# A change to a kernel

A Trainium2 kernel in raw Bass. Each change is traced through the code before it is run; then its result is given, and at the end why.

## The inputs

From the reference program:

~~~python
D_MODEL = 2048
BATCH = 1
SEQ = 256
DEPTH = 1
CHUNK = 64
EPS = 1e-6
ATTN_HEADS = 16
ATTN_KV_HEADS = 2
ATTN_HEAD_DIM = 64
ATTN_GROUP = ATTN_HEADS // ATTN_KV_HEADS
ATTN_WIDTH = ATTN_HEADS * ATTN_HEAD_DIM
ATTN_KV_WIDTH = ATTN_KV_HEADS * ATTN_HEAD_DIM
WINDOW = 128
WINDOW_CHUNKS = WINDOW // CHUNK
HG_WIDTH = D_MODEL - ATTN_WIDTH
HG_EXPAND = 128
HG_HEADS = HG_WIDTH // HG_EXPAND
HG_KEY_DIM = HG_EXPAND
HG_VAL_DIM = HG_WIDTH // HG_HEADS
HG_KEY_WIDTH = HG_HEADS * HG_KEY_DIM
D_MIX = ATTN_WIDTH + HG_WIDTH
D_FF = 5632
CONV_WIDTH = 3
SPLIT_SIZES = (ATTN_WIDTH, ATTN_KV_WIDTH, ATTN_KV_WIDTH, HG_KEY_WIDTH, HG_KEY_WIDTH, HG_WIDTH, HG_WIDTH)
SPLIT_POINTS = tuple(int(s) for s in np.cumsum(SPLIT_SIZES)[:-1])
D_IN_PROJ = int(sum(SPLIT_SIZES))
kernel_name = "hybrid_swa_hgrn2_convffn"
_drawn_inputs = setup_inputs
def setup_inputs(seed: int = 0) -> dict:
    key = jax.random.key(seed)
    ks = jax.random.split(key, 16)
    nrm = jax.random.normal
    return {
        "x": nrm(ks[0], (BATCH, SEQ, D_MODEL), jnp.float32),
        "attn_norm": 1.0 + 0.02 * nrm(ks[1], (DEPTH, D_MODEL), jnp.float32),
        "w_in": nrm(ks[2], (DEPTH, D_MODEL, D_IN_PROJ), jnp.float32) * D_MODEL ** -0.5,
        "q_norm": 1.0 + 0.02 * nrm(ks[3], (DEPTH, ATTN_HEAD_DIM), jnp.float32),
        "k_norm": 1.0 + 0.02 * nrm(ks[4], (DEPTH, ATTN_HEAD_DIM), jnp.float32),
        "attn_sinks": 0.5 * nrm(ks[5], (DEPTH, ATTN_HEADS), jnp.float32),
        "hg_lb_logits": 0.5 * nrm(ks[6], (DEPTH + 1, HG_KEY_WIDTH), jnp.float32),
        "hg_norm": 1.0 + 0.02 * nrm(ks[7], (DEPTH, HG_VAL_DIM), jnp.float32),
        "w_out": nrm(ks[8], (DEPTH, D_MIX, D_MODEL), jnp.float32) * D_MIX ** -0.5,
        "ffn_norm": 1.0 + 0.02 * nrm(ks[9], (DEPTH, D_MODEL), jnp.float32),
        "w_ffn_up": nrm(ks[10], (DEPTH, D_MODEL, 2 * D_FF), jnp.float32) * D_MODEL ** -0.5,
        "ffn_conv_w": nrm(ks[11], (DEPTH, CONV_WIDTH, 2 * D_FF), jnp.float32) * CONV_WIDTH ** -0.5,
        "ffn_conv_b": 0.01 * nrm(ks[12], (DEPTH, 2 * D_FF), jnp.float32),
        "w_ffn_down": nrm(ks[13], (DEPTH, D_FF, D_MODEL), jnp.float32) * D_FF ** -0.5,
    }
def setup_inputs(seed=0):
    import zlib
    import numpy as np
    out = dict(_drawn_inputs(seed))
    spreads = {}
    factors = {'attn_norm': 3.967,
     'q_norm': 8.0,
     'k_norm': 8.0,
     'attn_sinks': 8.0,
     'hg_norm': 6.236,
     'ffn_norm': 11.593,
     'ffn_conv_b': 24.499}
    for name, (base, spread) in spreads.items():
        noise = np.random.default_rng([zlib.crc32(name.encode()), seed]).standard_normal(out[name].shape)
        drawn = base * np.exp(spread * noise) if base else spread * noise
        out[name] = __import__('jax').numpy.asarray(drawn.astype(out[name].dtype))
    for name, factor in factors.items():
        out[name] = (out[name] * factor).astype(out[name].dtype)
    return out
~~~

## The kernel

This version passes the check below. Parts that the changes do not touch are left out, as marked.

~~~python
import concourse.bass as bass
from concourse import mybir
from contextlib import ExitStack
F32 = mybir.dt.float32
F32R = mybir.dt.float32r
I32 = mybir.dt.int32
ACT = mybir.ActivationFunctionType
ALU = mybir.AluOpType
AX = mybir.AxisListType.X
P = 128
D_MODEL, SEQ, CHUNK = 2048, 256, 64
EPS = 1e-6
HEADS, KV_HEADS, HEAD_DIM = 16, 2, 64
HG_HEADS, HG_DIM = 8, 128
D_FF, CONV = 5632, 3
KT = D_MODEL // P
KT_FF = D_FF // P
# ... lines 18 to 22 left out
GC = 256
# ... lines 24 to 34 left out
NARROW = 32
NL = len(LEVELS)
HALF = P // 2
UP_GROUPS = D_FF // GC
OUT_GROUPS = D_MODEL // GT
COLUMN_TILES = [slice(0, HALF), slice(HALF, P)]
NARROW_TILES = [slice(k, k + NARROW) for k in range(0, P, NARROW)]
CHUNKS = KT // 4
Q_F0 = 1 + Q_GROUPS
QUADS_OUT = KT // 8
Q_OUT = Q_F0 + 4 * PAIRS
Q_UP = Q_OUT + QUADS_OUT * OUT_GROUPS
# ... lines 47 to 66 stand in the diff
            turn += 1
# ... lines 68 to 74 stand in the diff
G_DOWN = G_UP + 2 * UP_GROUPS
KEYS = 2 * P
PENALTIES = 12
FAR = -1e34
ROW = P * 4
EXP_MAX = 2.0 ** 62
FORGET_MIN = 2.0 ** -63
def hybrid_layer(nc, x, attn_norm, w_in, q_norm, k_norm, sinks, lb_logits, hg_norm, w_out,
                 ffn_norm, w_up, conv_w, conv_b, w_down, out):
    ctx = ExitStack()
    with ctx:
        def sb(name, shape, dt=F32):
            return ctx.enter_context(nc.sbuf_tensor(name, shape, dt))
        def sem(name):
            return ctx.enter_context(nc.semaphore(name))
# ... lines 90 to 135 left out
        def sb_at(place, name, shape, dt=F32):
            size = 4
            for n in shape[1:]:
                size *= n
            start = place[0]
            place[0] += size
            place[0] += -place[0] % ROW
            assert place[0] <= place[1], name
            return nc.alloc_sbuf_tensor_at(name, shape, dt, offset=start)
        early = region("early_region", 18 * ROW)
        place = list(early)
# ... lines 147 to 150 left out
        small = region("small_region", 8448)
        place = list(small)
# ... lines 153 to 156 left out
        place = list(small)
        U = sb_at(place, "U", [P, 2, SEQ + 2])
        C = sb_at(place, "C", [P, 2, 2, SEQ])
        large = region("large_region", KT_FF * 2 * SEQ * 4)
        place = list(large)
        mix = sb_at(place, "mix", [P, KT, 2 * SEQ], F32R)
        FE = sb_at(place, "FE", [P, 2, SEQ])
        setup_place = list(place)
# ... lines 165 to 172 left out
        shared = list(place)
# ... lines 174 to 180 left out
        ahead_of_e = list(place)
        E = sb_at(place, "E", [P, NL + 1, 2, 2 * SEQ // 2])
        penalty = sb_at(ahead_of_e, "penalty", [P, PENALTIES, KEYS])
        place = list(setup_place)
# ... lines 185 to 189 left out
        PR = sb_at(place, "PR", [P, 4, KEYS])
        top = sb_at(place, "top", [P, 4, TT])
        place = list(setup_place)
        PT = sb_at(place, "PT", [P, 2, 2, 2, 2, P])
        exp_sink = sb("exp_sink", [P, 2, TT, 4])
        den = sb("den", [P, 2, TT, 4])
        place = list(shared)
        squares = sb_at(place, "squares", [P, TT, D_MODEL])
        place = list(large)
        gated = sb_at(place, "gated", [P, KT_FF, 2 * SEQ], F32R)
        place = list(early)
        s_tiles = [(sb_at(place, f"s_hi{n}", [P, 3, P], F32R), sb_at(place, f"s_lo{n}", [P, 3, P], F32R))
# ... lines 202 to 209 stand in the diff
        def raw_and_lo(name, first, n):
            return sb_blocks(name, first, n), sb_blocks(name + "_lo", first, n, F32R)
        slots = [raw_and_lo("slot0", 0, 7), raw_and_lo("slot1", 7, 7), raw_and_lo("slot2", 32, 7)]
        slot3 = [raw_and_lo("slot3a", 14, 2), raw_and_lo("slot3b", 30, 2)]
        hi_slots = [sb_blocks("hi_slot0", 16, 7, F32R), sb_blocks("hi_slot1", 23, 7, F32R)]
        partial = sb_blocks("partial", 39, 1)[:, 0, :]
        u_sums = nc.dram_tensor("u_sums", (SEVENS * 2 * P, 2 * GT), F32)
        u_sums_v = u_sums.ap().rearrange("(n j p) (c m) -> n j p c m", j=2, p=P, m=GT)
        parked = nc.dram_tensor("x2_parked", (SEQ, D_MODEL), F32)
        parked_v = parked.ap().rearrange("(t p) n -> p t n", p=P)
        bank = [ctx.enter_context(nc.psum_tensor(f"bank{i}", [P, 512], F32)) for i in range(8)]
        loaded = [sem(f"loaded{i}") for i in range(RING)]
# ... lines 222 to 257 left out
            sem("forget_scaled"), sem("forget_made"), sem("log_made"), sem("k_made"), sem("sum_made"))
        exponents_made, decays_made, silu_q, q_scaled, silu_g = (
            sem("exponents_made"), sem("decays_made"), sem("silu_q"), sem("q_scaled"), sem("silu_g"))
        centre_made = sem("centre_made")
        halves_copied, halves_added = sem("halves_copied"), sem("halves_added")
        v_made, levels_made, st_written, st_turn, st_made, negated = (
            sem("v_made"), sem("levels_made"), sem("st_written"), sem("st_turn"), sem("st_made"),
            sem("negated"))
        o_made, o_squared, o_ln, o_rs = sem("o_made"), sem("o_squared"), sem("o_ln"), sem("o_rs")
        o_gated, o_turned, hg_hi, hg_lo = sem("o_gated"), sem("o_turned"), sem("hg_hi"), sem("hg_lo")
        u_cleared, tap2, tap1, tap0 = sem("u_cleared"), sem("tap2"), sem("tap1"), sem("tap0")
        silu_a, ab_made, gated_hi, gated_lo = (
# ... lines 270 to 277 stand in the diff
            sem("partial_copied"), sem("partial_step"), sem("q5_added"), sem("merged"))
        banks_merged = sem("banks_merged")
        bank_done, out_added = sem("bank_done"), sem("out_added")
        stored = sem("stored")
        w_in_v = w_in.rearrange("(k p) n -> p k n", p=P)
        w_ig_v = w_in[:, COL_HI:COL_HG + HG_HEADS * HG_DIM].rearrange("(k p) (a n) -> p k a n", p=P, a=2)
        w_out_v = w_out.rearrange("(k p) n -> p k n", p=P)
        w_up_v = w_up.rearrange("(k p) n -> p k n", p=P)
        w_down_v = w_down.rearrange("(k p) n -> p k n", p=P)
        x_v = x.rearrange("(t p) n -> p t n", p=P)
        out_v = out.rearrange("(t p) n -> p t n", p=P)
        def pair_of(group):
# ... lines 290 to 307 left out
        OF_I, OF_G = slice(0, GC), slice(GC, 2 * GC)
        CROSS, WITHIN = slice(P, 2 * P), 2 * P
        def loads_until(quad):
            if isinstance(quad, int):
                return quad + 1 + sum(q <= quad for q in IG_QUADS)
            return quad + 1 + len(IG_QUADS)
        def level_columns(l):
            return l // 4, (l % 4) * P
        def q_of(pair, at):
            return pair * QUADRUPLES + at
        def is_seven(pair, at):
            return PATTERNS[pair][at] == "S"
        def seven_of(pair, at):
            return pair * SEVENS + SEVEN_AT[pair].index(at)
        def pieces_of(q):
# ... lines 323 to 338 stand in the diff
            return slots[SLOT_OF[q]][as_lo][:, blocks_of(q, piece), :]
        def raw_of(q, piece):
            return slot_of(q, piece, 0)
        def lo_slot(q, piece):
# ... lines 343 to 354 stand in the diff
        def bank_c(pair, t, b):
            return sums_of[pair][2 * t + b]
        def bank_p1(pair):
            return sums_of[1 - pair][0]
        def bank_q5(pair):
            return sums_of[1 - pair][1]
        def bank_p6(pair):
            return sums_of[1 - pair][2]
        def bank_p7(pair):
            return sums_of[1 - pair][3]
        def out_columns(pair, b):
# ... lines 366 to 372 stand in the diff
        AS_MERGED = [(1, 0), (0, 0), (0, 1), (1, 1)]
        LAST_BANKS = [(b, t) for b in range(2) for t in range(TT)]
        def halves(ap, width):
            v = ap.rearrange("p (n two w) -> p n two w", two=2, w=width)
            return v[:, :, 0, :], v[:, :, 1, :]
        block = ctx.enter_context(nc.Block())
        @block.sync
        def _(sp):
            def load_unit(quad, i, view, row, rows_n, col, cols_n):
                sp.wait_ge(units_split, quad * RING + i + 1)
                sp.dma_start(raw[:, i, :].rearrange("p (k n) -> p k n", k=rows_n),
# ... lines 384 to 387 left out
            for t in range(TT):
                sp.dma_start(xt[:, t, :], x_v[:, t, :]).then_inc(x_loaded[t], 16)
            load_channels(0, w_in_v, COL_KV)
            sp.dma_start(rows[LB:LB + 2 * HG_HEADS, 0, :], lb_logits.rearrange("l (h c) -> (l h) c", c=P))\
                .then_inc(small_loaded, 16)
            for i in range(2):
                c = slice(i * HEAD_DIM, (i + 1) * HEAD_DIM)
                sp.dma_start(rows[Q_GAIN:Q_GAIN + 1, 0, c], q_norm).then_inc(small_loaded, 16)
                sp.dma_start(rows[K_GAIN:K_GAIN + 1, 0, c], k_norm).then_inc(small_loaded, 16)
            sp.dma_start(rows[HG_GAIN:HG_GAIN + 1, 0, :], hg_norm).then_inc(small_loaded, 16)
            sp.dma_start(rows[0:N_CONV, 1, :], conv_b.rearrange("a (r c) -> (a r) c", c=P))\
                .then_inc(conv_loaded, 16)
            for tap in range(CONV):
                sp.dma_start(rows[0:N_CONV, 2 + tap, :],
                             conv_w[tap:tap + 1, :].rearrange("a (r c) -> (a r) c", c=P))\
                    .then_inc(conv_loaded, 16)
            sp.dma_start(sink[:, :], sinks.broadcast_to([P, HEADS])).then_inc(conv_loaded, 16)
            with sp.Fori(0, Q_GROUPS) as g:
                load_channels(g + 1, w_in_v, g * GC + COL_Q)
            def load_i_and_g(quad, j):
                for u in range(2 * RING):
                    q, i = quad + u // RING, u % RING
                    sp.wait_ge(units_split, q * RING + i + 1)
                    for k in range(2):
                        sp.dma_start(raw[:, i, k * GT:(k + 1) * GT].rearrange("p (a n) -> p a n", a=2),
                                     w_ig_v[:, 2 * u + k, :, bass.ds(j * GC, GC)]).then_inc(loaded[i], 16)
            load_channels(Q_F0, w_in_v, COL_HF)
            load_channels(Q_F0 + 1, w_in_v, COL_HQ)
            with sp.Fori(0, PAIRS - 1) as j:
                load_i_and_g(j * 4 + Q_F0 + 2, j)
                load_channels(j * 4 + Q_F0 + 4, w_in_v, j * GC + COL_HF + GC)
                load_channels(j * 4 + Q_F0 + 5, w_in_v, j * GC + COL_HQ + GC)
            load_i_and_g(Q_OUT - 2, PAIRS - 1)
            with sp.Fori(0, OUT_GROUPS) as n:
                for c in range(QUADS_OUT):
                    for i in range(RING):
                        load_unit(n * QUADS_OUT + Q_OUT + c, i, w_out_v, 8 * c + 2 * i, 2, n * GT, GT)
# ... lines 425 to 436 stand in the diff
                    unit = piece_number(q, piece)
                    sp.wait_ge(units_split, unit + 1)
# ... lines 439 to 454 stand in the diff
                wait_for_slot(q, "b")
                sp.dma_start(raw_of(q, "b")[:, 0:2, :].rearrange("p b m -> p (b m)"),
                             w_down_v[:, 2 * n + 1, out_both(pair)]).then_inc(b_loaded, 16)
                sp.dma_start(raw_of(q, "b")[:, 2, :], u_sums_v[n, 0, :, pair, :]).then_inc(b_loaded, 16)
            def load_four(pair, at):
                q = q_of(pair, at)
                for r, piece in enumerate("ab"):
# ... lines 462 to 468 stand in the diff
            sp.wait_ge(sums_added, 16 * 2 * SEVENS)
            for pair in range(COLUMN_PAIRS):
                for at in range(QUADRUPLES):
                    if q_of(pair, at) < OLD_RING:
                        continue
                    if is_seven(pair, at):
# ... lines 475 to 484 stand in the diff
            pool.sem_inc(units_used, RING)
            pool.sem_inc(groups_evacuated, BANK_PAIRS)
            for s in (st_made, ab_made):
                pool.sem_inc(s, FREE)
            pool.memset(ident[:, :], 0.0).then_inc(setup_step, 1)
            pool.wait_ge(setup_step, 1)
            pool.affine_select(out=ident[:, :], in_=ident[:, :], compare_op=ALU.not_equal, fill=1.0,
                               base=0, pattern=[[-1, P]], channel_multiplier=1).then_inc(ident_made, 1)
            pool.memset(eps[:, :], EPS)
            pool.memset(level_mask[:, :, :, :], 1.0).then_inc(setup_step, 1)
            pool.memset(block_mask[:, :, :], 1.0).then_inc(setup_step, 1)
# ... lines 496 to 498 left out
            def keep_where_positive(ap, base, pattern, channel_multiplier):
                return pool.affine_select(out=ap, in_=ap, compare_op=ALU.is_ge, fill=0.0, base=base,
                                          pattern=pattern, channel_multiplier=channel_multiplier)
            pool.wait_ge(setup_step, 4)
            pool.memset(tile_start[:, :].rearrange("p (n w) -> p n w", w=P)[:, :, 0:1], 0.0)
            for l, w in enumerate(MASKED_LEVELS):
# ... lines 505 to 509 left out
            for l, w in enumerate(MASKED_LEVELS):
# ... lines 511 to 527 left out
            def wait_for_step(step):
                pool.wait_ge(units_used, (Q_F0 + 3) * RING + step * SUM_STEP[0] // SUM_STEP[1] + RING)
            def column_block(tile, c):
                return w_down_v[:, tile, :].rearrange("p (pair c m) -> p pair c m", c=2, m=GT)[:, :, c, :]
            for n in range(SEVENS):
# ... lines 533 to 542 left out
        def _(act):
# ... lines 544 to 571 left out
            def first_squares(t, half):
                c = slice(half * (D_MODEL // 2), (half + 1) * (D_MODEL // 2))
# ... lines 574 to 776 left out
            def second_norm(n):
                act.wait_ge(groups_evacuated, G_OUT + n + 1 + BANK_PAIRS)
                c = slice(n * GT, (n + 1) * GT)
# ... lines 780 to 804 left out
            def last_tap(n, ab, g):
                act.wait_ge(groups_evacuated, n + BANK_PAIRS + G_UP + 1)
                for c in range(2):
                    col = g * 2 + ab * (N_CONV // 2) + c
                    act.activation(C[:, ab, c, :], U[:, c, 2:SEQ + 2], ACT.Identity,
                                   scale=cols[:, bass.ds(col + conv_col(2), 1)],
                                   bias=cols[:, bass.ds(col + C_BIAS, 1)]).then_inc(tap2, 1)
            def a_work(g, quad):
# ... lines 813 to 817 left out
                a = C[:, 0, :, :].rearrange("p c t -> p (c t)")
                act.activation(a, a, ACT.Silu).then_inc(silu_a, 1)
                for i in range(2, RING):
                    make_hi(quad, i)
            def b_work(g, quad):
                make_hi(quad, 0)
                last_tap(g * 2 + 1, 1, g)
                make_hi(quad, 1)
                make_hi(quad, 2)
                act.wait_ge(ab_made, g + 1 + FREE)
                act.copy(gated[:, bass.ds(g * 2, 2), 0:SEQ], C[:, 1, :, :]).then_inc(gated_hi, 1)
                make_hi(quad, 3)
            def hi_of_sums(g):
# ... lines 831 to 847 stand in the diff
                for piece in pieces_of(q):
                    if piece == "c":
                        act.wait_ge(t4_made, seven_of(pair, at) + 1)
                    else:
                        wait_for_down(act, q, piece)
                    if q == OLD_RING:
                        act.wait_ge(units_split, {"a": LAST_OLD - 3, "b": LAST_OLD - 1, "c": LAST_OLD}[piece] + 1 + RING)
                    elif q == OLD_RING + 1:
# ... lines 856 to 862 stand in the diff
            def copy_partial(pair):
                wait_until_used(act, piece_number(q_of(pair, SEVEN_AT[pair][-1]), "c"))
                act.copy(partial, bank_p1(pair)[:, :]).then_inc(partial_copied, 1)
            for pair in range(COLUMN_PAIRS):
# ... lines 867 to 873 stand in the diff
                act.wait_ge(out_added, 4 + n + 1)
                act.dma_start(out_v[:, t, out_columns(1, b)], x2[:, t, b * GT:(b + 1) * GT]).then_inc(stored, 16)
            for n, half in enumerate((FIRST_HALF, SECOND_HALF)):
                c = out_columns(1, 1)
                act.wait_ge(out_added, 8 + n)
                act.dma_start(out_v[:, 1, c.start + half.start:c.start + half.stop],
                              x2[:, 1, GT + half.start:GT + half.stop]).then_inc(stored, 16)
            act.wait_ge(stored, 16 * (1 + len(LAST_BANKS) + 1))
        @block.vector
        def _(dve):
            def make_lo(quad, i):
# ... lines 885 to 896 left out
            def second_lo_round(k, t, n, out_b):
                dve.wait_ge(h_hi, n + 1)
                for i in range(4):
                    col = X_GAIN[1] + 4 * k + i
                    tokens = slice(t * P, (t + 1) * P)
# ... lines 902 to 938 left out
            for h in range(2):
                s = slice(h * HEAD_DIM, (h + 1) * HEAD_DIM)
# ... lines 941 to 958 left out
            first, second = slice(0, CHUNK), slice(CHUNK, P)
# ... lines 960 to 1013 left out
            def bias_and_max(g, pair):
# ... lines 1015 to 1017 left out
                for half in range(2):
# ... lines 1019 to 1022 left out
                    for t in range(TT):
                        k = slice(t * P, (t + 1) * P)
# ... lines 1025 to 1075 left out
            def hg_mix_lo(j):
                dve.wait_ge(hg_hi, j + 1)
                rows_of = slice(2 * j + KT // 2, 2 * j + 2 + KT // 2)
# ... lines 1079 to 1171 left out
            def gather_scores(j, h):
# ... lines 1173 to 1182 left out
                for l, w in enumerate(MASKED_LEVELS):
# ... lines 1184 to 1263 left out
            def taps(n, ab, g, quad):
                dst = U[:, :, 2:SEQ + 2]
                evacuate(G_UP + ab, n, (n + Q_UP + 1) * RING, dst)
                make_lo(quad, 0)
                for tap, before, after in ((1, tap2, tap1), (0, tap1, tap0)):
                    for c in range(2):
                        col = g * 2 + ab * (N_CONV // 2) + c + conv_col(tap)
                        dve.wait_ge(before, n * 2 + c + 1)
                        dve.scalar_tensor_tensor(C[:, ab, c, :], U[:, c, tap:tap + SEQ],
                                                 cols[:, bass.ds(col, 1)], C[:, ab, c, :],
# ... lines 1274 to 1279 left out
            def b_work(g, quad, sums_too=False):
# ... lines 1281 to 1283 left out
                a = C[:, 0, :, :].rearrange("p c t -> p (c t)")
                b = C[:, 1, :, :].rearrange("p c t -> p (c t)")
# ... lines 1286 to 1288 left out
                dve.tensor_tensor(gated[:, bass.ds(g * 2, 2), SEQ:2 * SEQ], C[:, 1, :, :],
                                  gated[:, bass.ds(g * 2, 2), 0:SEQ].bitcast(F32), ALU.subtract)\
                    .then_inc(gated_lo, 1)
# ... lines 1292 to 1294 left out
            def sums_of_activations(g):
                blocks = C[:, 1, :, :].rearrange("p c (t m) -> p (c t) m", t=TT)
                a11, a21, a12, a22 = [blocks[:, n, :] for n in range(4)]
                dve.wait_ge(gated_lo, g + 1)
# ... lines 1299 to 1305 left out
            def lo_of_sums(g):
                blocks = C[:, 1, :, :].rearrange("p c (t m) -> p (c t) m", t=TT)
                dve.wait_ge(s_rounded, g + 1)
                dve.tensor_tensor(gated[:, 2 * g, SEQ + P:2 * SEQ], blocks[:, 0, :],
                                  gated[:, 2 * g, P:2 * P].bitcast(F32), ALU.subtract)
                dve.tensor_tensor(s_tiles[g][1][:, :, :], blocks[:, 1:4, :],
                                  s_tiles[g][0][:, :, :].bitcast(F32), ALU.subtract).then_inc(s_split, 1)
            for g in range(SEVENS):
# ... lines 1314 to 1316 left out
            with dve.Fori(SEVENS, UP_GROUPS - 1) as g:
                a_work(g, g * 2 + Q_UP + 2)
                b_work(g, g * 2 + Q_UP + 3)
            a_work(UP_GROUPS - 1, Q_DOWN)
            b_work(UP_GROUPS - 1, Q_DOWN + 1)
            c0, c1 = slice(0, GT), slice(GT, 2 * GT)
            def free_the_banks(pair):
                wait_until_used(dve, piece_number(q_of(pair, SEVEN_AT[pair][-1]), "c"))
# ... lines 1325 to 1331 left out
                dve.tensor_tensor(partial_of_p7, partial, bank_p7(pair)[:, :], ALU.add).then_inc(banks_merged, 1)
            def rest_of_merge(pair):
                dve.wait_ge(banks_merged, 4 * pair + 4)
                dve.tensor_tensor(x2[:, 0, c0], x2[:, 0, c0], partial, ALU.subtract)
                dve.tensor_tensor(x2[:, 1, c1], x2[:, 1, c1], partial_of_p7, ALU.add)
                dve.tensor_tensor(x2[:, 1, c0], x2[:, 1, c0], partial_of_p7, ALU.subtract).then_inc(merged, 1)
            def split(q, piece):
                dve.wait_ge(units_hi, piece_number(q, piece) + 1)
                dve.tensor_tensor(lo_slot(q, piece), raw_of(q, piece), hi_slot(q, piece).bitcast(F32),
                                  ALU.subtract).then_inc(units_split, 1)
            def sums_of_weights(pair, at):
                q, s = q_of(pair, at), seven_of(pair, at)
# ... lines 1344 to 1352 stand in the diff
                dve.wait_ge(t2_made, s + 1)
                dve.tensor_tensor(t4, t2, b22, ALU.add).then_inc(t4_made, 1)
            def lo_of(pair, at):
                q = q_of(pair, at)
                for piece in pieces_of(q):
                    if piece == "b" and is_seven(pair, at):
# ... lines 1359 to 1364 stand in the diff
                dve.wait_ge(merged, pair + 1)
                for n, (b, t) in enumerate(LAST_BANKS):
                    c = slice(b * GT, (b + 1) * GT)
                    if n < len(LAST_BANKS) - 1 or pair == 1:
                        dve.wait_ge(bank_done, pair * (len(LAST_BANKS) - 1) + n + 1)
                    else:
                        wait_until_used(dve, piece_number(q_of(pair, QUADRUPLES - 1), "b"))
                    dve.tensor_tensor(x2[:, t, c], x2[:, t, c], bank_c(pair, t, b)[:, :], ALU.add)\
                        .then_inc(out_added, 1)
            for pair in range(COLUMN_PAIRS):
                for at in range(QUADRUPLES):
                    if q_of(pair, at) >= OLD_RING:
                        lo_of(pair, at)
# ... lines 1378 to 1385 stand in the diff
            second = slice(GT + GT // 2, 2 * GT)
            dve.tensor_tensor(x2[:, 1, second], x2[:, 1, second], last_half(1), ALU.add).then_inc(out_added, 1)
        @block.tensor
        def _(pe):
            def transpose(dst, src, n=P):
                return pe.transpose(dst, src, ident[0:n, 0:n])
            def keep_busy(times):
                for _ in range(times):
                    pe.matmul(bank[7][:, 0:P], all_mean[:, :], all_mean[:, :], start=True, stop=True)
            def turn_x(n, t):
                for i in range(2):
                    last = transpose(bank_x[n][:, i * SEQ + t * P:i * SEQ + (t + 1) * P],
# ... lines 1398 to 1409 left out
            def high(i, banks, first, final):
                for k in range(4):
                    for b in range(2):
                        c = slice(k * GC + b * P, k * GC + (b + 1) * P)
# ... lines 1414 to 1416 left out
            def low(i, banks):
                for k in range(4):
                    for b in range(2):
                        c = slice(k * GC + b * P, k * GC + (b + 1) * P)
# ... lines 1421 to 1445 left out
            def k_tile_w_in(i, tile, k, dst):
                x_hi, x_lo = hs[:, tile, 0:SEQ], hs[:, tile, SEQ:2 * SEQ]
                for b in range(2):
                    c = slice(k * GC + b * P, k * GC + (b + 1) * P)
# ... lines 1450 to 1532 left out
            def scores(g):
# ... lines 1534 to 1538 left out
                rows_of = [slice(half * HEAD_DIM, (half + 1) * HEAD_DIM) for half in range(2)]
                for pair in range(2):
                    for t in range(TT):
                        at = pair * KEYS + t * P
                        for half in range(2):
                            r = rows_of[half]
                            for c in range(2):
                                queries = slice(t * P + c * CHUNK, t * P + (c + 1) * CHUNK)
# ... lines 1547 to 1572 left out
            def times_v(g):
# ... lines 1574 to 1577 left out
                c = slice(kv * HEAD_DIM, (kv + 1) * HEAD_DIM)
# ... lines 1579 to 1582 left out
                for part in range(2):
                    q = slice(part * CHUNK, (part + 1) * CHUNK)
                    for half in range(2):
                        last = pe.matmul(o[half][:, :, 1, q], vt[:, 1 + part, c], PT[:, g % 2, 1, half, :, q],
# ... lines 1587 to 1630 left out
            def head_scores():
                for h in range(2):
                    tile = slice(h * P, (h + 1) * P)
# ... lines 1634 to 1643 left out
                for l in reversed(range(NL - 1)):
                    b, at_l = level_columns(l)
                    for h in range(2):
                        for t in range(TT):
                            token, right = h * SEQ + t * P, (h * TT + t) * HALF
                            at = at_l + t * HALF
                            for s in COLUMN_TILES if 2 * LEVELS[l] > NARROW else NARROW_TILES:
                                q = slice(s.start // 2, s.stop // 2)
# ... lines 1652 to 1673 left out
            def output(j):
                pe.wait_ge(st_made, j * 2 + 2 + FREE)
                pe.wait_ge(v_made, j + 1)
                for h in range(2):
                    v = slice(h * P, (h + 1) * P)
# ... lines 1679 to 1737 left out
            with pe.Fori(1, UP_GROUPS) as g:
                for ab in range(2):
                    pe.wait_ge(groups_evacuated, g * 2 + ab + G_UP + 1)
                    quad_channels(g * 2 + ab + Q_UP, pair_of(G_UP + ab))
# ... lines 1742 to 1745 left out
            def of_gated(tile, t):
                return (gated[:, tile, t * P:(t + 1) * P], gated[:, tile, SEQ + t * P:SEQ + (t + 1) * P])
            def hi_and_lo(q, piece, m):
                if q < OLD_RING:
                    i, c = piece_number(q, piece) % RING, slice(m * GT, (m + 1) * GT)
                    return w_hi[:, i, c], w_lo[:, i, c]
                return hi_slot(q, piece)[:, m, :], lo_slot(q, piece)[:, m, :]
            def four(pair, at):
                q = q_of(pair, at)
                for r, piece in enumerate("ab"):
                    pe.wait_ge(units_split, piece_number(q, piece) + 1 + RING)
                    for n, (b, t) in enumerate(AS_MERGED if pair == 1 and at == 0 and r == 0 else LAST_BANKS):
                        if pair == 1 and at == 0 and r == 0:
                            pe.wait_ge(banks_merged, n + 1)
                        last = three(bank_c(pair, t, b), *of_gated(2 * K_PAIR_AT[pair][at] + r, t),
# ... lines 1761 to 1765 left out
            def last_by_banks(pair):
                at = QUADRUPLES - 1
                q = q_of(pair, at)
                def add(n, r, c=slice(0, GT), dst=None, start=False):
                    b, t = LAST_BANKS[n]
                    piece = "ab"[r]
                    pe.wait_ge(units_split, piece_number(q, piece) + 1 + RING)
                    w_hi_of, w_lo_of = hi_and_lo(q, piece, b)
                    return three(bank_c(pair, t, b)[:, c] if dst is None else dst,
                                 *of_gated(2 * K_PAIR_AT[pair][at] + r, t), w_hi_of[:, c], w_lo_of[:, c],
                                 start, r == 1)
                for n in range(len(LAST_BANKS) - 1):
                    add(n, 0)
                    add(n, 1).then_inc(bank_done, 1)
                add(3, 0, FIRST_HALF)
                add(3, 1, FIRST_HALF).then_inc(bank_done, 1)
                pe.wait_ge(banks_merged, 4 * (pair + 1))
                add(3, 0, SECOND_HALF, last_half(pair), True)
                add(3, 1, SECOND_HALF, last_half(pair)).then_inc(units_used, 2)
            def seven(pair, at):
# ... lines 1786 to 1792 stand in the diff
                three(bank_p1(pair), *of_gated(2 * n, 0), *hi_and_lo(q, "a", 0), first, final)
                three(bank_p7(pair), *sum_3, *hi_and_lo(q, "a", 1), first, final).then_inc(units_used, 1)
                pe.wait_ge(units_split, piece_number(q, "b") + 1 + RING)
                three(bank_c(pair, 0, 0), *minus_sum_4, *hi_and_lo(q, "b", 0), False, False)
                three(bank_c(pair, 0, 1), *of_gated(2 * n + 1, 0), *hi_and_lo(q, "b", 1), False, False)
                three(bank_q5(pair), *sum_1, *hi_and_lo(q, "b", 2), first, final).then_inc(units_used, 1)
                pe.wait_ge(units_split, piece_number(q, "c") + 1 + RING)
                three(bank_p6(pair), *sum_2, *hi_and_lo(q, "c", 0), first, final)
                three(bank_c(pair, 1, 1), *of_gated(2 * n + 1, 1), *hi_and_lo(q, "c", 1), False, False)\
                    .then_inc(units_used, 1)
            for pair in range(COLUMN_PAIRS):
                for at in range(QUADRUPLES):
                    if pair == 0 and at == SEVEN_AT[0][0]:
                        pe.wait_ge(groups_evacuated, G_DOWN + BANK_PAIRS)
                        pe.wait_ge(s_split, SEVENS)
                    if pair == 0 and at == QUADRUPLES - 1:
                        pe.wait_ge(gated_lo, UP_GROUPS)
                    if pair == 1 and at == SEVEN_AT[1][0]:
# ... lines 1811 to 1820 left out
def kernel(**inputs):
# ... lines 1822 to 1827 left out
    for name in _INS:
# ... lines 1829 to 1832 left out
        args.append(nc.dram_tensor(f"in_{name}_dram", a.shape, _mybir.dt.from_np(a.dtype),
                                   kind="ExternalInput").ap())
    out = nc.dram_tensor("out_dram", (SEQ, D_MODEL), _mybir.dt.float32, kind="ExternalOutput").ap()
# ... lines 1836 to 1838 left out
~~~

## The check

Each version is built for the chip and then run in the instruction-level simulator with its race detector on. The run must end, and the outputs must be finite and agree with the reference within bounds. A version can fail by a data race, a semaphore race, a deadlock, NaN or inf, wrong values, a read of memory that it has not written, or a refusal by the build. The simulator fills memory that was never written with NaN and refuses most reads of bytes that still belong to an earlier tile.

## Change 1, to the kernel above

~~~diff
--- before.py
+++ after.py
@@ -47,20 +47,27 @@
 Q_DOWN = Q_UP + 2 * UP_GROUPS
 QUADRUPLES = KT_FF // 2
 COLUMN_PAIRS = OUT_GROUPS // 2
-PATTERNS = ["CCCCSSSSCSSSCSSSSCSSSC", "CCSSCSSSCSSSCSSSSCSSCC"]
+PATTERNS = ["CCCCSSSSSDSSSSSDSSSSSc", "CcSSDSSSSSDSSSSSDSSSCc"]
+KINDS = "".join(PATTERNS)
 SEVENS = PATTERNS[0].count("S")
 SEVEN_AT = [[at for at, kind in enumerate(pattern) if kind == "S"] for pattern in PATTERNS]
-EIGHT_AT = [[at for at, kind in enumerate(pattern) if kind == "C"] for pattern in PATTERNS]
-K_PAIR_AT = [[SEVEN_AT[pair].index(at) if at in SEVEN_AT[pair] else SEVENS + EIGHT_AT[pair].index(at)
+EIGHT_AT = [[at for at, kind in enumerate(pattern) if kind != "S"] for pattern in PATTERNS]
+RESIDENT_SUMS = 14
+PARKED_SUMS = SEVENS - RESIDENT_SUMS
+LAST_PARKED_TURN = 6
+FIRST_PARKED_TURN = LAST_PARKED_TURN - PARKED_SUMS + 1
+SEVEN_ORDER = [*range(FIRST_PARKED_TURN), *range(RESIDENT_SUMS, SEVENS), *range(FIRST_PARKED_TURN, RESIDENT_SUMS)]
+K_PAIR_AT = [[SEVEN_ORDER[SEVEN_AT[pair].index(at)] if at in SEVEN_AT[pair] else SEVENS + EIGHT_AT[pair].index(at)
               for at in range(QUADRUPLES)] for pair in range(COLUMN_PAIRS)]
+ADDED_BEHIND = (23, "a")
 MERGE_BEHIND = [(22, "a"), (43, "b")]
 OLD_RING = 4
 SLOTS = 4
 SMALL_SLOT = SLOTS - 1
 def slots_in_turn():
     slot_of, turn = [None] * OLD_RING, 0
-    for kind in "".join(PATTERNS)[OLD_RING:]:
-        if kind == "C" and SMALL_SLOT not in slot_of[-2:]:
+    for kind in KINDS[OLD_RING:]:
+        if kind in "CD":
             slot_of.append(SMALL_SLOT)
         else:
             slot_of.append(turn % SMALL_SLOT)
@@ -68,7 +75,7 @@
     return slot_of
 SLOT_OF = slots_in_turn()
 HI_SLOTS = 2
-SUM_STEP = (14, 3)
+SUM_STEP = (13, 3)
 SCRATCH = 1024
 G_OUT = 0
 G_UP = G_OUT + OUT_GROUPS
@@ -202,8 +209,13 @@
                    for n in range(3)]
         place = [more_start, xt_region[1]]
         s_tiles += [(sb_at(place, f"s_hi{n}", [P, 3, P], F32R), sb_at(place, f"s_lo{n}", [P, 3, P], F32R))
-                    for n in range(3, SEVENS - 1)]
+                    for n in range(3, RESIDENT_SUMS - 1)]
         s_tiles.append((sb("s_hi_top", [P, 3, P], F32R), sb("s_lo_top", [P, 3, P], F32R)))
+        at_the_end = gated[:, KT_FF - 2:KT_FF, 0:3 * P]
+        s_tiles += [[at_the_end[:, n, :].rearrange("p (c m) -> p c m", m=P) for n in range(2)]] * PARKED_SUMS
+        parked_sums = sb_at(list(small), "parked_sums", [P, PARKED_SUMS, 2, 3, P], F32R)
+        sums_in_dram = nc.dram_tensor("s_parked", (P, PARKED_SUMS * 2 * 3 * P), F32)
+        sums_in_dram_v = sums_in_dram.ap().rearrange("p (s n m) -> p s n m", n=2, m=3 * P)
         x2 = sb_at(list(small), "x2", [P, TT, 2 * GT])
         def sb_blocks(name, first, n, dt=F32):
             return sb_at([hs_region[0] + first * GT * 4, nc.sbuf_base], name, [P, n, GT], dt)
@@ -270,8 +282,10 @@
             sem("silu_a"), sem("ab_made"), sem("gated_hi"), sem("gated_lo"))
         summed_step, s_made, s_rounded, s_split = (
             sem("summed_step"), sem("s_made"), sem("s_rounded"), sem("s_split"))
+        sum_parked, sums_back = sem("sum_parked"), sem("sums_back")
         x2_parked, x2_back = sem("x2_parked"), sem("x2_back")
         down_loaded = {piece: [sem(f"down_loaded_{piece}{n}") for n in range(SLOTS)] for piece in "ab"}
+        four_loaded = {piece: [sem(f"four_loaded_{piece}{n}") for n in range(SMALL_SLOT)] for piece in "ab"}
         t2_made, t4_made = sem("t2_made"), sem("t4_made")
         sums_copied, sums_added = sem("sums_copied"), sem("sums_added")
         partial_copied, partial_step, q5_added, merged = (
@@ -323,16 +337,29 @@
             return "abc" if is_seven(*divmod(q, QUADRUPLES)) else "ab"
         def piece_number(q, piece):
             return Q_DOWN * RING + sum(len(pieces_of(n)) for n in range(q)) + "abc".index(piece)
-        def piece_before(q, piece, before):
-            return piece_number(before, piece if piece in pieces_of(before) else "b")
-        def slot_before(q):
-            before = [m for m in range(OLD_RING, q) if SLOT_OF[m] == SLOT_OF[q]]
-            return before[-1] if before else None
+        def last_piece_in(q, piece, same_place, blocks):
+            last = []
+            for n in range(*blocks(q, piece).indices(7)):
+                users = [piece_number(m, p) for m in range(OLD_RING, q) if same_place(m) for p in pieces_of(m)
+                         if n in range(*blocks(m, p).indices(7))]
+                if users:
+                    last.append(users[-1])
+            return max(last) if last else None
+        def raw_piece_before(q, piece):
+            return last_piece_in(q, piece, lambda m: SLOT_OF[m] == SLOT_OF[q], raw_blocks_of)
+        def hi_piece_before(q, piece):
+            return last_piece_in(q, piece, lambda m: m % HI_SLOTS == q % HI_SLOTS, blocks_of)
         LAST_OLD = piece_number(OLD_RING - 1, "b")
         def blocks_of(q, piece):
             if is_seven(*divmod(q, QUADRUPLES)):
                 return {"a": slice(0, 2), "b": slice(2, 5), "c": slice(5, 7)}[piece]
-            return {"a": slice(0, 2), "b": slice(2, 4)}[piece]
+            if KINDS[q] in "Dd":
+                return {"a": slice(3, 5), "b": slice(5, 7)}[piece]
+            return {"a": slice(0, 2), "b": slice(5, 7)}[piece]
+        def raw_blocks_of(q, piece):
+            if SLOT_OF[q] == SMALL_SLOT:
+                return {"a": slice(0, 2), "b": slice(2, 4)}[piece]
+            return blocks_of(q, piece)
         def slot_of(q, piece, as_lo):
             if SLOT_OF[q] == SMALL_SLOT:
                 return slot3["ab".index(piece)][as_lo][:, :, :]
@@ -343,12 +370,16 @@
             return slot_of(q, piece, 1)
         def hi_slot(q, piece):
             return hi_slots[q % HI_SLOTS][:, blocks_of(q, piece), :]
-        def down_loads(q, piece):
+        def in_large_slot(q):
+            return KINDS[q] in "cd"
+        def loaded_of(q, piece):
+            return (four_loaded if in_large_slot(q) else down_loaded)[piece][SLOT_OF[q]]
+        def down_loads(q):
             n = sum(is_seven(*divmod(m, QUADRUPLES)) + 1 for m in range(OLD_RING, q + 1)
-                    if SLOT_OF[m] == SLOT_OF[q])
+                    if SLOT_OF[m] == SLOT_OF[q] and in_large_slot(m) == in_large_slot(q))
             return 16 * n
         def wait_for_down(engine, q, piece):
-            engine.wait_ge(down_loaded[piece][SLOT_OF[q]], down_loads(q, piece))
+            engine.wait_ge(loaded_of(q, piece), down_loads(q))
         def wait_until_used(engine, number):
             engine.wait_ge(units_used, number + 1 + RING)
         sums_of = [[bank[4], bank[5], bank[6], bank[7]], [bank[0], bank[1], bank[2], bank[3]]]
@@ -366,7 +397,10 @@
             return slice((2 * pair + b) * GT, (2 * pair + b + 1) * GT)
         def out_both(pair):
             return slice(2 * pair * GT, 2 * (pair + 1) * GT)
-        FETCH_AT = [9, 11, 13, 15]
+        X2_PARTS = [(1, 1), (1, 0), (0, 0), (0, 1)]
+        X2_PARTS_APART = 2 - (PARKED_SUMS - 1)
+        SUMS_BACK_AT = [5, 7]
+        X2_BACK_AT = [[5, 5, 17, 17], [13, 13, 19, 19]]
         FIRST_HALF, SECOND_HALF = slice(0, GT // 2), slice(GT // 2, GT)
         def last_half(pair):
             return bank_q5(pair)[:, FIRST_HALF]
@@ -425,12 +459,20 @@
             with sp.Fori(0, UP_GROUPS) as g:
                 load_channels(g * 2 + Q_UP, w_up_v, g * GC)
                 load_channels(g * 2 + Q_UP + 1, w_up_v, g * GC + D_FF)
+            def fetch_sums(pair):
+                if pair == 0:
+                    sp.wait_ge(gated_lo, UP_GROUPS)
+                    sp.wait_ge(sum_parked, 16 * PARKED_SUMS)
+                else:
+                    sp.wait_ge(stored, 16)
+                sp.dma_start(parked_sums[:, :, :, :, :].rearrange("p s n c m -> p (s n c m)").bitcast(F32),
+                             sums_in_dram.ap()).then_inc(sums_back, 16)
             def fetch_x2(pair, part):
                 if part == 0 and pair == 0:
                     sp.wait_ge(x2_parked, 16 * OUT_GROUPS)
-                if part == 0 and pair == 1:
-                    sp.wait_ge(stored, 16)
-                t, b = divmod(part, 2)
+                t, b = X2_PARTS[part]
+                if part == X2_PARTS_APART:
+                    wait_until_used(sp, piece_number(q_of(pair, SEVEN_AT[pair][LAST_PARKED_TURN]), "c"))
                 sp.dma_start(x2[:, t, b * GT:(b + 1) * GT], parked_v[:, t, out_columns(pair, b)]).then_inc(x2_back, 16)
             def load_old(q):
                 for r, piece in enumerate("ab"):
@@ -439,16 +481,16 @@
                     sp.dma_start(raw[:, unit % RING, :], w_down_v[:, 2 * K_PAIR_AT[0][q] + r, out_both(0)])\
                         .then_inc(loaded[unit % RING], 16)
             def wait_for_slot(q, piece):
-                before = slot_before(q)
+                before = raw_piece_before(q, piece)
                 if before is not None:
-                    wait_until_used(sp, piece_before(q, piece, before))
+                    wait_until_used(sp, before)
                 elif SLOT_OF[q] == 2:
                     wait_until_used(sp, LAST_OLD - 3 if piece == "a" else LAST_OLD - 1)
                 elif SLOT_OF[q] == SMALL_SLOT and piece == "b":
                     wait_until_used(sp, LAST_OLD)
             def load_seven(pair, at):
                 q, n = q_of(pair, at), K_PAIR_AT[pair][at]
-                a_loaded, b_loaded = down_loaded["a"][SLOT_OF[q]], down_loaded["b"][SLOT_OF[q]]
+                a_loaded, b_loaded = loaded_of(q, "a"), loaded_of(q, "b")
                 wait_for_slot(q, "a")
                 sp.dma_start(raw_of(q, "a")[:, 0, :], w_down_v[:, 2 * n, out_columns(pair, 1)]).then_inc(a_loaded, 16)
                 sp.dma_start(raw_of(q, "a")[:, 1, :], u_sums_v[n, 1, :, pair, :]).then_inc(a_loaded, 16)
@@ -462,7 +504,7 @@
                     wait_for_slot(q, piece)
                     sp.dma_start(raw_of(q, piece).rearrange("p b m -> p (b m)"),
                                  w_down_v[:, 2 * K_PAIR_AT[pair][at] + r, out_both(pair)])\
-                        .then_inc(down_loaded[piece][SLOT_OF[q]], 16)
+                        .then_inc(loaded_of(q, piece), 16)
             for q in range(OLD_RING):
                 load_old(q)
             wait_until_used(sp, Q_DOWN * RING - 1)
@@ -475,10 +517,11 @@
                         load_seven(pair, at)
                     else:
                         load_four(pair, at)
-                    if at in FETCH_AT:
-                        if pair == 0 and at == FETCH_AT[0]:
-                            sp.wait_ge(gated_lo, UP_GROUPS)
-                        fetch_x2(pair, FETCH_AT.index(at))
+                    if at == SUMS_BACK_AT[pair]:
+                        fetch_sums(pair)
+                    for part in range(len(X2_PARTS)):
+                        if at == X2_BACK_AT[pair][part]:
+                            fetch_x2(pair, part)
         @block.gpsimd
         def _(pool):
             pool.sem_inc(units_split, RING)
@@ -831,17 +874,27 @@
                 blocks = C[:, 1, :, :].rearrange("p c (t m) -> p (c t) m", t=TT)
                 if g == 7:
                     act.wait_ge(x2_parked, 16 * OUT_GROUPS)
+                if g > RESIDENT_SUMS:
+                    act.wait_ge(sum_parked, 16 * (g - RESIDENT_SUMS))
                 act.wait_ge(s_made, g + 1)
                 act.copy(gated[:, 2 * g, P:2 * P], blocks[:, 0, :])
                 act.copy(s_tiles[g][0][:, :, :], blocks[:, 1:4, :]).then_inc(s_rounded, 1)
-            for g in range(SEVENS):
+            def park_sums(g):
+                act.wait_ge(s_split, g + 1)
+                act.dma_start(sums_in_dram_v[:, g - RESIDENT_SUMS, :, :], at_the_end.bitcast(F32))\
+                    .then_inc(sum_parked, 16)
+            for g in range(SEVENS + 1):
                 a_work(g, g * 2 + Q_UP + 2)
+                if g > RESIDENT_SUMS:
+                    park_sums(g - 1)
                 b_work(g, g * 2 + Q_UP + 3)
-                hi_of_sums(g)
-            with act.Fori(SEVENS, UP_GROUPS - 1) as g:
+                if g < SEVENS:
+                    hi_of_sums(g)
+            with act.Fori(SEVENS + 1, UP_GROUPS - 1) as g:
                 a_work(g, g * 2 + Q_UP + 2)
                 b_work(g, g * 2 + Q_UP + 3)
             a_work(UP_GROUPS - 1, Q_DOWN)
+            act.wait_ge(sum_parked, 16 * PARKED_SUMS)
             b_work(UP_GROUPS - 1, Q_DOWN + 1)
             def hi_of(pair, at):
                 q = q_of(pair, at)
@@ -856,7 +909,7 @@
                         act.wait_ge(units_split, LAST_OLD + 1 + RING)
                         wait_until_used(act, {"a": LAST_OLD - 3, "b": LAST_OLD - 2, "c": LAST_OLD - 1}[piece])
                     else:
-                        wait_until_used(act, piece_before(q, piece, q - HI_SLOTS))
+                        wait_until_used(act, hi_piece_before(q, piece))
                     act.copy(hi_slot(q, piece), raw_of(q, piece)).then_inc(units_hi, 1)
                     if (q, piece) in MERGE_BEHIND:
                         copy_partial(MERGE_BEHIND.index((q, piece)))
@@ -867,7 +920,7 @@
                 for at in range(QUADRUPLES):
                     if q_of(pair, at) >= OLD_RING:
                         hi_of(pair, at)
-                    if pair == 1 and at == 2:
+                    if pair == 1 and at == 1:
                         act.wait_ge(out_added, 4)
                         act.dma_start(out_v[:, :, out_both(0)], x2[:, :, :]).then_inc(stored, 16)
             for n, (b, t) in enumerate(LAST_BANKS[:-1]):
@@ -1344,9 +1397,9 @@
                 b21, b22, t1 = [raw_of(q, "b")[:, m, :] for m in range(3)]
                 t2, t4 = [raw_of(q, "c")[:, m, :] for m in range(2)]
                 wait_for_down(dve, q, "b")
-                before = slot_before(q)
+                before = raw_piece_before(q, "c")
                 if before is not None:
-                    wait_until_used(dve, piece_before(q, "c", before))
+                    wait_until_used(dve, before)
                 elif SLOT_OF[q] == 2:
                     wait_until_used(dve, LAST_OLD)
                 dve.tensor_tensor(t2, t1, b21, ALU.add).then_inc(t2_made, 1)
@@ -1359,6 +1412,8 @@
                         sums_of_weights(pair, at)
                         dve.wait_ge(t4_made, seven_of(pair, at) + 1)
                     split(q, piece)
+                    if (q, piece) == ADDED_BEHIND:
+                        add_last(0)
                     if (q, piece) in MERGE_BEHIND:
                         free_the_banks(MERGE_BEHIND.index((q, piece)))
             def add_last(pair):
@@ -1378,8 +1433,6 @@
                     for merging in range(COLUMN_PAIRS):
                         if q_of(pair, at) == MERGE_BEHIND[merging][0]:
                             rest_of_merge(merging)
-                    if pair == 1 and at == 0:
-                        add_last(0)
             add_last(1)
             wait_until_used(dve, piece_number(q_of(1, QUADRUPLES - 1), "b"))
             dve.wait_ge(out_added, 8)
@@ -1786,7 +1839,11 @@
                 q, n = q_of(pair, at), K_PAIR_AT[pair][at]
                 turn = SEVEN_AT[pair].index(at)
                 first, final = turn == 0, turn == SEVENS - 1
-                s_hi, s_lo = s_tiles[n]
+                if n >= RESIDENT_SUMS:
+                    pe.wait_ge(sums_back, 16 * (pair + 1))
+                    s_hi, s_lo = [parked_sums[:, n - RESIDENT_SUMS, r, :, :] for r in range(2)]
+                else:
+                    s_hi, s_lo = s_tiles[n]
                 sum_3, minus_sum_4, sum_1 = [(s_hi[:, m, :], s_lo[:, m, :]) for m in range(3)]
                 sum_2 = of_gated(2 * n, 1)
                 pe.wait_ge(units_split, piece_number(q, "a") + 1 + RING)
~~~

### Trace

1. Hunks in order.
- Patterns: kinds D and c are new; SEVENS, SEVEN_ORDER, K_PAIR_AT, slot turns and SUM_STEP change.
- s_tiles: one entry becomes a view of `gated` tiles 42 and 43; `parked_sums` (SBUF, at `small`) and `sums_in_dram` are new.
- Semaphores: sum_parked, sums_back, six four_loaded.
- Slot helpers: raw_piece_before, hi_piece_before, raw_blocks_of, loaded_of, down_loads.
- x2 fetch: new part order and places. SP: fetch_sums, and moved waits.
- ACT: park_sums, one more unrolled group, a wait before the last b_work, the store at pair 1 at 1.
- DVE: add_last(0) moves behind (23,"a"). PE: seven() reads parked_sums.

2. Constants. Pattern 0 is 4 C, 5 S, D, 5 S, D, 5 S, c = 22; pattern 1 is C, c, 2 S, D, 5 S, D, 5 S, D, 3 S, C, c = 22. Both have 15 S, so SEVENS is 15 (it was 14), PARKED_SUMS 1, FIRST_PARKED_TURN 6, and SEVEN_ORDER = 0..5, 14, 6..13: a permutation of 15. The fours get K pairs 15..21. KT_FF is 44, so 15 + 7 = 22 pairs are covered once in each column pair.

3. s_tiles. Three early entries, range(3,13) gives ten, then the top: 14, exactly the old layout. Entry 14 is `at_the_end[:, n, :]` viewed as [P,3,128]. The write `s_tiles[g][0][:, :, :]` has the same shape. No resident space is added.

4. Are tiles 42 and 43 free while they hold sums? ACT writes half 0 at g=14, DVE half 1 in lo_of_sums(14) after `s_rounded`. Their ordinary writer is b_work(21). ACT runs `act.wait_ge(sum_parked, 16 * PARKED_SUMS)` before b_work(21), and the one DMA is the only incrementer. DVE's gated_lo of that group reads the hi half that ACT writes there; its exact wait is left out. Earlier tenants of the large region belong to phases before the up projection. The DMA at g=15 follows `act.wait_ge(s_split, g + 1)` with g=14, i.e. 15, which DVE reaches without needing anything ACT does after the park. Shapes: [P,2,384] to `sums_in_dram_v[:, 0, :, :]`, also [P,2,384]. Closed.

5. Loop counts. ACT unrolls 0..15, calls hi_of_sums for 0..14, then Fori(16,21), then 21. DVE unrolls 0..14, Fori(15,21), then 21. Both make 22 groups. `g > RESIDENT_SUMS` never holds inside hi_of_sums for g ≤ 14, so no extra wait there.

6. parked_sums against x2. Both start at `small`. parked_sums takes 1*2*3*128*4 = 3072 bytes. x2 parts are 2048 bytes: (0,0) at 0, (0,1) at 2048, (1,0) at 4096, (1,1) at 6144. The overlap is with (0,0) and (0,1). X2_PARTS fetches (1,1) and (1,0) first; X2_PARTS_APART is 2, so part 2 waits until the seven at turn 6 has used piece "c". Turn 6 is at 11 in pair 0 and at 9 in pair 1, and n=14 is read only there. Part 3 follows on SP. Closed.

7. First write of `small` in pair 0: U and C live there until the up phase ends. fetch_sums waits `gated_lo, UP_GROUPS` and sum_parked 16 at at=5, and the x2 parts at 5 follow on the same sequencer. In pair 1, fetch_sums at q=29 waits `stored` 16. Only the pair 0 store can supply it, since the later ones need out_added above 4. That replaces the removed wait of fetch_x2 for part 0 at 13. PE waits sums_back 16, then 32; the second DMA cannot start before the pair 0 store, so the first wait has one source.

8. Dtypes. The DMA reads and writes F32 through bitcast views. The Trainium skill's DMA page says that a float32r destination is a cast, SWDGE only; `.bitcast(F32)` on the destination avoids this. The values were rounded by ACT and DVE before parking, so bits survive. Whether the builder demands that the producer of a float32r operand carry that dtype is not shown by the code; this remains a risk.

9. Raw slots. Large turns: q4..8 = 0,1,2,0,1; q10..14 = 2,0,1,2,0; q16..20 = 1,2,0,1,2; q21=0, q23=1, q24=2, q25=0; q43=2. Small: q9, 15, 22, 26, 32, 38, 42. Piece q21 b uses blocks 5:7; the predecessor is q18 c. For q25, c waits q21 b, b waits q18 b, a waits q21 a. First users q4, q5 have none, q6 takes the `SLOT_OF[q] == 2` branch, q9 the small one. Closed.

10. Hi slots. q9 (D) takes 3:5 and 5:7, predecessors q7 b and q7 c. q11 b (2:5) waits the maximum of q7 b and q9 a, which is q9 a; q11 a waits q7 a, rightly, as D leaves 0:2 alone. q25 b waits q19 b because c leaves 2:5 alone. From q=6 on every block has a user (q4 and q5 are both S), so no None is passed. Closed.

11. Load counts. q21, q23, q43 each wait 16 on their own four_loaded. S counts skip c, with two DMAs per piece, and wait for the full total, as the DMA page requires. SP increments the same choice, `loaded_of(q, piece)`. Closed.

12. Does add_last(0) after split(23,a) form a cycle? It needs merged 1 (rest_of_merge(0), after q22 on DVE) and PE's end of q21. PE's q21 can need at most banks_merged 4, made behind (22,"a"). copy_partial there waits q20 c, before q21. ACT's hi of q23 needs q21 used, which also comes first. The ACT store after q23 waits out_added 4, which DVE reaches without q23 b. For pair 1, MERGE_BEHIND (43,"b") waits q41 c, and the hi of 43 b waits q41 c too. No cycle.

13. Early fours: K pairs 15..18 on q0..3, one higher than before. Is gated 18 ready? No explicit wait for `gated` stands before them. PE's last up group waits groups_evacuated for index 43; if BANK_PAIRS is 4 (eight banks), index 39 has been evacuated, which DVE does in group 19 after b_work(18). K 18 is then just covered. K 19 at q9 and 20 at q15 follow the `G_DOWN + BANK_PAIRS` wait; K 21 follows `gated_lo, UP_GROUPS`. This closes under that reading.

14. u_sums grows to 15*2 blocks with the same SEVENS loops, and SP waits 16*2*15. The 13/3 pace only moves pool waits earlier per step. If there are four steps per seven, 60*13/3 = 260 units against 56*14/3 = 261 before.

15. No definite fault is met. The remaining risks, in rank, are the builder's view of float32r bytes written by DMA, and the ordering for K 18. The riskiest new access is the reuse of the parked_sums bytes by x2 part (0,0); `if part == X2_PARTS_APART:` with its units_used wait closes it. A pass is forecast.

Verdict before the run: it passes the check (chance of passing: 73 in 100).

### Result

The version passed the check. It also gave the right result on a Trainium2 chip.

## Why change 1 passed

A near version failed with a semaphore race:

~~~text
SemaphoreRace: SP (I-735) increments semaphore 217:down_loaded_b0 from 176 to 192 and is not ordered after Activation (I-2846)'s wait for it >= 176, which can be met by SP (I-716) (incremented it to 176) and also by this update: on hardware the wait may pass after either.
~~~

From that version to this one:

~~~diff
--- before.py
+++ after.py
@@ -286,4 +286,5 @@
         x2_parked, x2_back = sem("x2_parked"), sem("x2_back")
         down_loaded = {piece: [sem(f"down_loaded_{piece}{n}") for n in range(SLOTS)] for piece in "ab"}
+        four_loaded = {piece: [sem(f"four_loaded_{piece}{n}") for n in range(SMALL_SLOT)] for piece in "ab"}
         t2_made, t4_made = sem("t2_made"), sem("t4_made")
         sums_copied, sums_added = sem("sums_copied"), sem("sums_added")
@@ -370,10 +371,14 @@
         def hi_slot(q, piece):
             return hi_slots[q % HI_SLOTS][:, blocks_of(q, piece), :]
-        def down_loads(q, piece):
+        def in_large_slot(q):
+            return KINDS[q] in "cd"
+        def loaded_of(q, piece):
+            return (four_loaded if in_large_slot(q) else down_loaded)[piece][SLOT_OF[q]]
+        def down_loads(q):
             n = sum(is_seven(*divmod(m, QUADRUPLES)) + 1 for m in range(OLD_RING, q + 1)
-                    if SLOT_OF[m] == SLOT_OF[q])
+                    if SLOT_OF[m] == SLOT_OF[q] and in_large_slot(m) == in_large_slot(q))
             return 16 * n
         def wait_for_down(engine, q, piece):
-            engine.wait_ge(down_loaded[piece][SLOT_OF[q]], down_loads(q, piece))
+            engine.wait_ge(loaded_of(q, piece), down_loads(q))
         def wait_until_used(engine, number):
             engine.wait_ge(units_used, number + 1 + RING)
@@ -486,5 +491,5 @@
             def load_seven(pair, at):
                 q, n = q_of(pair, at), K_PAIR_AT[pair][at]
-                a_loaded, b_loaded = down_loaded["a"][SLOT_OF[q]], down_loaded["b"][SLOT_OF[q]]
+                a_loaded, b_loaded = loaded_of(q, "a"), loaded_of(q, "b")
                 wait_for_slot(q, "a")
                 sp.dma_start(raw_of(q, "a")[:, 0, :], w_down_v[:, 2 * n, out_columns(pair, 1)]).then_inc(a_loaded, 16)
@@ -500,5 +505,5 @@
                     sp.dma_start(raw_of(q, piece).rearrange("p b m -> p (b m)"),
                                  w_down_v[:, 2 * K_PAIR_AT[pair][at] + r, out_both(pair)])\
-                        .then_inc(down_loaded[piece][SLOT_OF[q]], 16)
+                        .then_inc(loaded_of(q, piece), 16)
             for q in range(OLD_RING):
                 load_old(q)
~~~

The count easiest to break is the load semaphore of a large raw slot that sevens and a "c" four share. Slot 0 holds sevens q4, q7, q11, q14, q18, then the four q21, then seven q25. On one semaphore for piece "b", five sevens with two DMAs give 160, q21 gives 176, and q25's first DMA gives 192: the message's numbers, so the pair is q21 "b" and q25 "b".

The new block map creates the overlap. q21 "b" takes raw blocks 5:7 and q25 "b" takes 2:5, so `raw_piece_before(q, piece)` makes SP wait only for q18 "b". SP's earlier wait for q25 "a" covers q21 "a" alone. Nothing holds q25's increment behind ACT's wait for q21 "b", nor behind the increments which that wait counts.

`(four_loaded if in_large_slot(q) else down_loaded)[piece][SLOT_OF[q]]` separates the two streams, and `down_loads` counts each alone. q21, q23 and q43 each get a semaphore pair incremented once per piece; a seven's next "b" load waits for the previous seven's "b" to be used.

The message names the missing order after the wait; order after the increments that the wait counted would also have been safe. The Trainium skill's DMA page gives the hardware ground: increments of two DMAs in flight can fill one count before the first has landed. The near version on a chip: not run.

The trace in hindsight. The forecast was right. Steps 9 and 11 decided the risky count: step 9 found that q25 "b" waits only for q18 "b", and step 11 that q21, q23 and q43 wait on semaphores of their own. Step 11 checked totals but did not join the two facts into the overlap that a shared semaphore would have exposed. The result settles step 8's doubt for this DMA only: the build took the float32r bytes that it writes, and the chip gave the right result. Step 13 rested on a guessed BANK_PAIRS, step 14 on a guessed four steps per seven; the pass shows no fault there but does not confirm either number.

To carry over. When a slot's pieces are remapped so that a later load may start both before an earlier load's wait has passed and before that earlier load has landed, check that the two loads do not count on one semaphore; correct totals alone do not order them.
